# A change to a kernel

A Trainium2 kernel in raw Bass. Each change is traced through the code before it is run; then its result is given, and at the end why.

## The inputs

From the reference program:

~~~python
D_MODEL = 1024
BATCH = 1
SEQ = 512
DEPTH = 1
DEC_BATCH = 1
DEC_SEQ = 512
PAST_LEN = 128
D_POOL = 512
POOL_WINDOWS = (2, 4, 8, 16)
N_POOL_GROUPS = len(POOL_WINDOWS)
POOL_GROUP = D_POOL // N_POOL_GROUPS
D_HYENA = 512
HYENA_ORDER = 2
SHORT_CONV = 3
FILTER_EMB = 33
FILTER_HIDDEN = 64
DECAY_TARGET = 1e-2
FAST_DECAY_PCT = 0.3
SLOW_DECAY_PCT = 1.5
N_BRANCH = 2
D_IN = D_POOL + (HYENA_ORDER + 1) * D_HYENA + N_BRANCH * D_MODEL
PEER_HEADS = 8
PEER_NKEYS = 128
PEER_EXPERTS = PEER_NKEYS * PEER_NKEYS
PEER_DQ = 256
PEER_DHALF = PEER_DQ // 2
PEER_TOPK = 16
TOKEN_BLOCK = 128
EPS = 1e-6
kernel_name = "pool_hyena_peer_gated_encoder"
_drawn_inputs = setup_inputs
def setup_inputs(seed: int = 0) -> dict:
    key = jax.random.key(seed)
    ks = jax.random.split(key, 26)
    f32 = jnp.float32
    nrm = lambda k, shape, scale: jax.random.normal(k, shape, f32) * scale
    L_ = DEPTH
    return {
        "x_prompt": nrm(ks[0], (BATCH, SEQ, D_MODEL), 1.0),
        "x_sample": nrm(ks[1], (DEC_BATCH, DEC_SEQ, D_MODEL), 1.0),
        "norm1_g": 1.0 + nrm(ks[2], (L_, D_MODEL), 0.05),
        "w_in": nrm(ks[3], (L_, D_MODEL, D_IN), D_MODEL ** -0.5),
        "pool_w": nrm(ks[4], (L_, N_POOL_GROUPS, POOL_GROUP, POOL_GROUP), POOL_GROUP ** -0.5),
        "pool_scale": 1.0 + nrm(ks[5], (L_, D_POOL), 0.1),
        "conv_w": nrm(ks[6], (L_, SHORT_CONV, (HYENA_ORDER + 1) * D_HYENA), SHORT_CONV ** -0.5),
        "conv_b": nrm(ks[7], (L_, (HYENA_ORDER + 1) * D_HYENA), 0.01),
        "filt_w1": nrm(ks[8], (L_, FILTER_EMB, FILTER_HIDDEN), FILTER_EMB ** -0.5),
        "filt_b1": nrm(ks[9], (L_, FILTER_HIDDEN), 0.1),
        "filt_f1": 1.0 + nrm(ks[10], (L_, FILTER_HIDDEN), 0.1),
        "filt_w2": nrm(ks[11], (L_, FILTER_HIDDEN, FILTER_HIDDEN), FILTER_HIDDEN ** -0.5),
        "filt_b2": nrm(ks[12], (L_, FILTER_HIDDEN), 0.1),
        "filt_f2": 1.0 + nrm(ks[13], (L_, FILTER_HIDDEN), 0.1),
        "filt_w3": nrm(ks[14], (L_, FILTER_HIDDEN, 2 * D_HYENA), 0.04 * FILTER_HIDDEN ** -0.5),
        "hyena_bias": nrm(ks[15], (L_, D_HYENA), 1.0),
        "w_pool_out": nrm(ks[16], (L_, D_POOL, D_MODEL), D_POOL ** -0.5),
        "w_hyena_out": nrm(ks[17], (L_, D_HYENA, D_MODEL), D_HYENA ** -0.5),
        "w_o": nrm(ks[18], (L_, D_MODEL, D_MODEL), D_MODEL ** -0.5),
        "norm2_g": 1.0 + nrm(ks[19], (L_, D_MODEL), 0.05),
        "peer_wq": nrm(ks[20], (L_, D_MODEL, PEER_HEADS * PEER_DQ), D_MODEL ** -0.5),
        "peer_keys": nrm(ks[21], (L_, PEER_HEADS, 2, PEER_NKEYS, PEER_DHALF), PEER_DHALF ** -0.5),
        "peer_u": nrm(ks[22], (L_, PEER_EXPERTS, D_MODEL), D_MODEL ** -0.5),
        "peer_v": nrm(ks[23], (L_, PEER_EXPERTS, D_MODEL), PEER_TOPK ** -0.5),
        "normf_g": 1.0 + nrm(ks[24], (D_MODEL,), 0.05),
    }
def setup_inputs(seed=0):
    import zlib
    import numpy as np
    out = dict(_drawn_inputs(seed))
    spreads = {}
    factors = {'conv_b': 4.427, 'filt_b1': 3.514, 'filt_f1': 5.539, 'filt_b2': 3.551, 'filt_f2': 6.09}
    for name, (base, spread) in spreads.items():
        noise = np.random.default_rng([zlib.crc32(name.encode()), seed]).standard_normal(out[name].shape)
        drawn = base * np.exp(spread * noise) if base else spread * noise
        out[name] = __import__('jax').numpy.asarray(drawn.astype(out[name].dtype))
    for name, factor in factors.items():
        out[name] = (out[name] * factor).astype(out[name].dtype)
    return out
~~~

## The kernel

This version passes the check below. Parts that the changes do not touch are left out, as marked.

~~~python
from contextlib import ExitStack
import concourse.bass as bass
import numpy as np
from concourse import mybir
F32 = mybir.dt.float32
F32R = mybir.dt.float32r
U32 = mybir.dt.uint32
ALU = mybir.AluOpType
ACT = mybir.ActivationFunctionType
X = mybir.AxisListType.X
P = 128
D = 1024
# ... lines 13 to 44 left out
class Mem:
# ... lines 46 to 55 left out
    def release(self):
# ... lines 57 to 61 left out
        while self.held:
# ... lines 63 to 69 left out
NG, ND = len(GATHERED), len(DENSE)
# ... lines 71 to 161 left out
def in_turn(*parts):
    parts = list(parts)
    while parts:
# ... lines 165 to 182 left out
class Walk:
# ... lines 184 to 187 left out
    def upto(self, now):
        while self.at is not None and self.at <= now:
# ... lines 190 to 207 left out
class Pre:
# ... lines 209 to 211 left out
    def __init__(self, m, dram, tag, seq, split, units, banks, ring, small, given=None):
        self.dram, self.tag, self.seq, self.split, self.units = dram, tag, seq, split, units
# ... lines 214 to 265 left out
        self.at_w = {u: i for i, u in enumerate(self.weights)}
        self.lows_of = [i for i, (kind, _) in enumerate(self.weights) if kind in split]
    def share(self, order):
        self.bank_of, self.before, self.guest, taken = [], [], {}, []
        last = [(-1, None, None)] * len(self.banks)
        for at, (reader, guest, held) in enumerate(order):
# ... lines 272 to 318 left out
        before = self.before[self.job[kind, n] + u]
        if before is not None:
            pe.wait_ge(*before)
    def sync(self, sp):
# ... lines 323 to 330 left out
        for kind, n in self.units:
# ... lines 332 to 346 left out
            if (kind, n) == ("z", 2 * CT - 1) or kind in ("f", "i"):
                while ci < {"z": 4, "f": n + 5, "i": len(self.consts)}[kind]:
# ... lines 349 to 402 left out
    def first_loads(self, sp):
# ... lines 404 to 407 left out
        for r, tile in enumerate((X1_T, V_T, X1_T + 1)):
# ... lines 409 to 430 left out
    def tensor(self, pe):
        S = self.small
        pe.wait_ge(S.here, S.ALL)
        for kind, n in self.units:
# ... lines 435 to 470 left out
            elif kind == "i":
                for u in range(CT):
                    self.free(pe, kind, n, u)
                for e, k in enumerate(DFT_ORDER):
# ... lines 475 to 530 left out
        S = self.small
# ... lines 532 to 637 left out
        S = self.small
# ... lines 639 to 749 left out
    def pool(self, dve, s, j):
# ... lines 751 to 753 left out
        while width < w:
# ... lines 755 to 764 left out
    def lows(self, pool):
        for i, wi in enumerate(self.lows_of):
# ... lines 767 to 773 left out
        self.dram, self.cols, self.banks = dram, cols, banks
# ... lines 775 to 896 left out
        arena, exact = m.sb("arena0", [P, 90 * KB]), m.sb("exact0", [P, 64 * KB], F32R)
# ... lines 898 to 973 left out
            for unit in units:
                next(pre, None)
                if unit == ("t1", 2 * LT - 1):
                    flt.sin(act, 1)
        @block.vector
        def _(dve):
            s = Steps(dve, steps)
            r = [Steps(dve, sem) for sem in steps_r]
            def route(i):
                dve.wait_ge(p.s_read, 2 * i + 2)
                for _ in in_turn(*(route_head(rooms[n], R.ranked[n], dve, r[n], p.sc[i % 2][:, GATHERED[n]], i) for n in range(2))):
                    pass
                dve.sem_inc(p.routed_here, 1)
            flt.argument(dve, s, 0)
            pre = p.vector(dve)
            next(pre)
            next(pre)
            for unit in units:
                if unit == ("o", 0):
                    dve.wait_ge(flt.kf_out, 16)
                next(pre, None)
                kind, n = unit
                if unit == ("t1", 2 * LT - 1):
                    flt.argument(dve, s, 1)
                for t in TAPS.get(unit, ()):
                    flt.decayed(dve, t)
                if unit == ("z", 5):
                    flt.even_odd(dve)
                for t in SPEC.get(unit, ()):
                    flt.keep_spec(dve, s, t)
                if kind == "s" and n % 2:
                    route(n // 2)
def beat_of(tick, lag, rows):
    if tick < lag:
        return int(tick)
    if tick < lag + 2 * (rows - lag):
        return int(lag + (tick - lag) / 2)
    return int(rows + tick - lag - 2 * (rows - lag))
def tick_of(n, lag, rows):
    return min(n, lag) + 2 * max(0, min(n, rows) - lag) + max(0, n - rows)
def second_and_experts(nc, dram, R, small, handed, out):
    NU, NV, NSC, NW, NO = 6, 7, 4, 3, 6
    Q, GJ = 4, 4
    ROWS = NG * P
    LAG = P + 6
    BEATS = ROWS + LAG
    TICKS = 2 * ROWS
    CHUNKS = TD // 8
    BLOCKS = TD // 32
    GROUPS = P // GJ
    JOBS = 2 * ND
    SOFT = tuple(range(TT))
    HERE = (4, 5)
    US = 1.5
    units = units_of(True)
    probe = Pre.span(units, ())
    LAST = beat_of(probe / US, LAG, ROWS)
    TURNED = beat_of(sum(Pre.span([u], ()) for u in units if u[0] not in ("q", "s")) / US, LAG, ROWS)
    EARLY = CHUNKS // ND * 2
    ROUTED = ((2, 112, 2), (3, 150, 2), (6, LAST + 50, 1), (7, 420, 1))
    CHOSEN = {1: (40, 1), 4: (LAST + 1, 4), 5: (LAST + 8, 2)}
    RANKED_AT = (2, 51, 149, 187, LAST + 4, LAST + 13, LAST + 124, 494)
    GATED_AT = (8, 58, 152, 191, LAST + 6, LAST + 20, LAST + 130, 502)
    GAP = 14
    DOT_AT = [n if n < 2 * P else max(n, 2 * P + GAP + 3 * (n - 2 * P) // 4) for n in range(ROWS)]
    assert 191 < LAST and LAST + 13 < 2 * P + GAP and LAST + 12 < P * 2 + 7 and LAST + 128 < 3 * P
    CHUNK_AT = [GATED_AT[2] + 3 + 3 * c for c in range(EARLY // 2)]
    CHUNK_AT += [CHUNK_AT[-1] + 3 + 3 * c for c in range(EARLY // 2)]
    CHUNK_AT += [max(CHUNK_AT[-1] + 3, GATED_AT[4]) + 3 + c + c // 2 for c in range(EARLY // 2)]
    BY_ACT = [c for c in range(CHUNKS) if c < EARLY or c % 2 == 0]
    BY_DVE = [c for c in range(CHUNKS) if c not in BY_ACT]
    ON_STAGE = [0 if k < 8 else k % 2 for k in range(BLOCKS)]
    FIRST = LAG + 2 * (CHUNK_AT[-1] + 6 - LAG)
    PACE = (TICKS - 16 - FIRST) / (P + 4.0)
    at_step = lambda k: beat_of(FIRST + PACE * k, LAG, ROWS)
    PRODUCT_AT = [at_step(j) for j in range(P)]
    JOB_AT = [at_step(GJ * (q // JOBS + 1) + (0.4, 0.8, 1.4, 1.8, 2.4, 2.8)[q % JOBS]) for q in range(GROUPS * JOBS)]
    WEIGHT_AT = [at_step(j + 0.6) for j in range(P)]
    GELU_AT = [at_step(j + 0.4) for j in range(P)]
    SUM_AT = [at_step(GJ * (q // JOBS + 1) + (0.9, 1.3, 1.9, 2.3, 2.9, 3.3)[q % JOBS]) for q in range(GROUPS * JOBS)]
# ... lines 1054 to 1061 stand in the diff
        u_row = [m.sb(f"u_row{b}", [P, D]) for b in range(NU)]
        v_all = m.sb("v_rows", [P, NV, D])
        v_row = [v_all[:, b] for b in range(NV)]
        xb = [m.sb(f"x_tile{b}", [P, D]) for b in range(2)]
        prod = [m.sb(f"prod{b}", [P, D]) for b in range(2)]
        rooms = [Room(prod[n]) for n in range(2)]
        ident = small.ident
        sc = [m.sb(f"sc{b}", [P, 2, NK]) for b in range(NSC)]
        key = m.sb("key", [P, 2, P])
        row_f, row_u = m.sb("row_f", [P, P]), [m.sb(f"row_u{b}", [P, P], U32) for b in range(2)]
        row_t = [m.sb(f"row_t{b}", [P, P], U32) for b in range(3)]
        lead = m.sb("lead", [P, H, TOPK])
        gate = [m.sb(f"gate{b}", [P, H, TOPK]) for b in range(2)]
        gate_d = m.sb("gate_d", [P, H, TOPK])
        gate_sum = m.sb("gate_sum", [P, H])
        dots = [m.sb(f"dots{b}", [P, P]) for b in range(2)]
        act_e = m.sb("act_e", [P, P])
        diag = m.sb("diag", [P, Q, 32 * 32])
        ss = m.sb("e_ss", [P, TT])
        sel_t = [m.sb(f"sel_t{b}", [P, 2, P]) for b in range(2)]
        gate_t, gate_n = [m.sb(f"gate_t{b}", [P, P]) for b in range(2)], [m.sb(f"gate_n{b}", [P, P]) for b in range(2)]
        tail = m.sb("arena", [P, 68 * KB])
        place = lambda kb, *shape: cut(handed.hand, int(kb * KB), *shape) if kb < 28 else cut(tail, int((kb - 28) * KB), *shape)
        uw = [place(28 + 4 * b, D) for b in range(NW)]
        vw = [place(kb, D) for kb in (40, 44, 48, 52, 88, 92)]
        x_t = place(16, KD, TD)
        gt = [place(6 * b, BLOCKS, GJ * 32) for b in range(2)]
        actd = [place(76 + 6 * b, GJ, TD) for b in range(2)]
        h, gain_f = place(56, D), place(60, D)
        acc = place(64, ND, D)
        gel = [cut(handed.hand, 12 * KB + b * TD, TD) for b in range(2)]
        stage = [place(kb, P, 32) for kb in (64, 0)]
        hot_a = [place(80 + 4 * b, 8, P) for b in range(2)]
        hot_b = [place(88 + 4 * b, 8, P) for b in range(2)]
        v_ps = [m.ps(f"v_ps{n}", [P, 512]) for n in range(2)]
        wide = [m.ps(f"wide_ps{n}", [P, 512]) for n in range(2)]
        job_ps = [m.ps(f"job_ps{n}", [P, 512]) for n in range(2)]
        turn_ps, gate_ps = m.ps("turn_ps", [P, 512]), m.ps("gate_ps", [P, 512])
        row_ps, tr_ps, act_ps = turn_ps[:, 0:P], turn_ps[:, P:512], turn_ps[:, P:2 * P]
        p = Pre(m, dram, "p1", 1, (), units, [wide[0], wide[1], job_ps[0], job_ps[1], gate_ps], 3, small, handed)
        at = place
        p.ss, p.rstd = at(60, 3 * LT), at(60.5, 3 * LT)
        p.gain = at(44, D)
        p.xn_hi, p.xn_lo = handed.xn, None
        p.w_raw = handed.w_raw
        p.normed = [at(48 + 4 * b, D) for b in range(2)]
        p.z, p.uc, p.uc0 = at(28, CT, L), [at(36 + 2 * b, L) for b in range(2)], [at(48 + 2 * b, L) for b in range(2)]
        p.sig = [[at(36 + 2 * b, L) for b in range(2)]]
        p.brp = at(40, CT, L)
        p.sq, p.pooled, p.inv_cnt = at(56, D), at(36, L), at(38, L)
        p.a_pad, p.sums = at(52, L + 2 * PAD), [at(54.0625 + 2.0625 * b, L + 2 * PAD) for b in range(2)]
        p.c_ring = [at(56 + 2 * b, L) for b in range(4)]
        p.mix = at(48, KD, L)
        p.h = at(28, LT, D)
        p.keys, p.q, p.sc = at(56, 2 * H, NK), [at(44 + 2 * b, L) for b in range(2)], [at(28 + 4 * b, LT, 2, NK) for b in range(2)]
        p.y = v_all[:, 0:4].rearrange("p a (b c) -> p (a b) c", b=2)
        p.zt = v_all[:, 4:6].rearrange("p a (b c) -> p (a b) c", b=2)
        p.kf0 = v_all[:, 6, 0:C]
        spare = diag[:].rearrange("p q c -> p (q c)")
        p.prods = [spare[:, b * L:(b + 1) * L] for b in range(4)]
        p.kf = [spare[:, (2 + b) * D:(3 + b) * D].rearrange("p (a c) -> p a c", a=2) for b in range(2)]
        u_in = [m.sem(f"e_u_in{b}") for b in range(NU)]
        v_in = [m.sem(f"e_v_in{b}") for b in range(NV)]
        sc_in = [m.sem(f"e_sc_in{b}") for b in range(NSC)]
        x_in = [m.sem(f"e_x_in{b}") for b in range(2)]
        uw_in = [m.sem(f"e_uw_in{b}") for b in range(NW)]
        vw_in = [m.sem(f"e_vw_in{b}") for b in range(NO)]
        gt_in = [m.sem(f"e_gt_in{b}") for b in range(2)]
        stage_out = [m.sem(f"e_stage_out{b}") for b in range(2)]
        const_in, xt_in, acc_in, h_in, scored, rows_done, rows_turned, rows_t_done, steps, steps_r0, steps_r1, dot_done = (m.sem(f"e_{n}") for n in (
            "const_in", "xt_in", "acc_in", "h_in", "scored", "rows_done", "rows_turned", "rows_t_done", "steps", "steps_r0", "steps_r1", "dot_done"))
        exp_done, gel_done, act_done, act_turned, diag_done, v_used, lead_done, gate_done = (m.sem(f"e_{n}") for n in (
            "exp_done", "gel_done", "act_done", "act_turned", "diag_done", "v_used", "lead_done", "gate_done"))
        sel_turned, sel_copied, a_done, sq_done, b_done, d_done, hot_used, evicted = (m.sem(f"e_{n}") for n in (
            "sel_turned", "sel_copied", "a_done", "sq_done", "b_done", "d_done", "hot_used", "evicted"))
        u_used, gel_read, weighted, job_done, summed = (m.sem(f"e_{n}") for n in (
            "u_used", "gel_read", "weighted", "job_done", "summed"))
        added, ms, root, inv, normed, stored, cleared, pre_gone = (m.sem(f"e_{n}") for n in (
            "added", "ms", "root", "inv", "normed", "stored", "cleared", "pre_gone"))
        order, unit, held = [], 0, ()
        for n in range(CHUNK_AT[EARLY]):
            while unit < len(units) and p.begin[units[unit]] <= tick_of(n, LAG, ROWS) * US:
                kind, i = units[unit]
                jobs = [job for job, owner in enumerate(p.owner) if owner[:2] == (kind, i)]
                order += [(p.read_by(job), None, ()) for job in jobs]
                if kind == "r" and i % KD in (0, KD - 1):
                    held = () if i % KD else tuple(jobs)
                unit += 1
            for c in range(EARLY):
                if n == CHUNK_AT[c] + 2:
                    order += [((evicted, 2 * c + u + 1), (c, u), held) for u in range(2)]
        assert unit == len(units)
        p.share(order)
        def gate_bank(c, u):
            return p.banks[p.guest[c, u][0]] if c < EARLY else (gate_ps, wide[0])[u]
        block = ctx.enter_context(nc.Block())
        END = BEATS + 24
        ADD_AT = [P * (g + 2) + 7 for g in range(NG)]
        assert ADD_AT[-1] < END
        @block.sync
        def _(sp):
            def load_x(g):
                tt = GATHERED[g]
                if g >= 2:
                    sp.wait_ge(dot_done, (g - 1) * P)
                sp.dma_start(xb[g % 2][:], dram["xn2"][:, tt * D:(tt + 1) * D]).then_inc(x_in[g % 2], 16)
            def load_scores(r, hd):
                k = r * H + hd
                if k >= NSC:
                    sp.wait_ge(scored, k - NSC + 1)
                sp.dma_start(sc[k % NSC][:].rearrange("p a k -> p (a k)"),
                             dram["scores"][ROUTED[r][0], hd]).then_inc(sc_in[k % NSC], 16)
            def load_h(g):
                tt = GATHERED[g]
                if g:
                    sp.wait_ge(stored, 16 * g)
                sp.dma_start(h, dram["h"][:, tt * D:(tt + 1) * D]).then_inc(h_in, 16)
            def load_dense(kind, j):
                if kind == 0:
                    if j >= NW:
                        sp.wait_ge(u_used, j - NW + 1)
                    sp.dma_start(uw[j % NW], dram["peer_ut"][j]).then_inc(uw_in[j % NW], 16)
                elif kind == 1:
                    if j >= 2:
                        sp.wait_ge(weighted, GJ * (j - 1))
# ... lines 1187 to 1194 stand in the diff
                sp.dma_start(out[tt // LT][tt % LT * P:(tt % LT + 1) * P, :], src).then_inc(stored, 16)
            pre = Walk(p.sync(sp))
            load_x(0)
            for hd in range(NSC):
                load_scores(0, hd)
            load_x(1)
            done = 0
            for n in range(END):
                pre.upto(tick_of(n, LAG, ROWS) * US)
                if n == TURNED + 4:
                    for b in range(2):
                        sp.wait_ge(p.n_out[b], 16 * sum(t % 2 == b for t in p.stored))
                    load_x(2)
                if n == LAST + 3:
                    assert pre.at is None
                    p.drain(sp)
                    sp.sem_inc(pre_gone, 1)
                    sp.wait_ge(p.scored, 2 * H)
                    load_h(0)
                    sp.dma_start(gain_f, dram["normf_g"].broadcast_to([P, D])).then_inc(const_in, 16)
                    for k in range(2 * H, 2 * H + NSC):
                        load_scores(2, k - 2 * H)
                for r in range(len(ROUTED)):
                    for hd in range(H):
                        k = r * H + hd
                        past = ROUTED[(k - NSC) // H]
                        if k >= NSC and not 2 * H <= k < 2 * H + NSC and n == past[1] + 8 // past[2] * ((k - NSC) % H + 1):
                            load_scores(r, hd)
                if n == LAST + 12:
                    sp.wait_ge(p.routed_here, H)
                    for d in range(ND):
                        sp.dma_start(x_t[:, :, d * P:(d + 1) * P], dram["xt"][:, d].rearrange("p (k q) -> p k q", k=KD)
                                     ).then_inc(xt_in, 16)
                    for j in range(NW):
                        load_dense(0, j)
                    for j in range(GJ):
                        load_dense(2, j)
                if n == CHUNK_AT[-1] + 5:
                    for b in range(2):
# ... lines 1234 to 1239 stand in the diff
                        done += 1
                for g in range(NG):
                    if g >= 3 and n == P * (g - 1) + 40:
                        load_x(g)
                    if n == ADD_AT[g] + 6 and g + 1 < NG:
                        put(GATHERED[g], h, g + 1)
                    if n == ADD_AT[g] + 30 and g + 1 < NG:
                        load_h(g + 1)
            put(GATHERED[NG - 1], h, NG)
            for d in range(ND):
                put(DENSE[d], acc[:, d], NG + d + 1)
            sp.wait_ge(stored, 16 * TT)
        @block.gpsimd
        def _(pool):
            def fetch_u(n):
                g, e = n // P, n % P
                if e == 0:
                    pool.wait_ge(rows_done, g + 1)
                if n >= NU:
                    pool.wait_ge(dot_done, n - NU + 1)
                pool.indirect_dma_start(u_row[n % NU][:], None, dram["peer_u"],
                                        bass.IndirectOffsetOnAxis(row_u[g % 2][:, e:e + 1], 0)).then_inc(u_in[n % NU], 16)
            def fetch_v(n):
                g, i = n // P, n % P
                t = i % Q * 32 + i // Q
                if i == 0:
                    pool.wait_ge(rows_t_done, g + 1)
                if n >= NV:
                    pool.wait_ge(v_used, n - NV + 1)
                pool.indirect_dma_start(v_row[n % NV], None, dram["peer_v"],
                                        bass.IndirectOffsetOnAxis(row_t[g % 3][:, t:t + 1], 0)).then_inc(v_in[n % NV], 16)
            pool.memset(p.a_pad, 0.0).then_inc(p.zeroed, 1)
            for n in range(BEATS):
                if n == LAG - 4:
                    pool.wait_ge(p.y_added, CT)
                    pool.memset(diag[:], 0.0).then_inc(cleared, 1)
                for r in range(ROWS):
                    if DOT_AT[r] == n:
                        fetch_u(r)
                if n >= LAG:
                    fetch_v(n - LAG)
        @block.tensor
        def _(pe):
            tr_reader = []
            def turn_free():
                if tr_reader:
                    pe.wait_ge(*tr_reader)
            def turn_rows(g):
                pe.wait_ge(rows_done, g + 1)
                if g:
                    pe.wait_ge(rows_t_done, g)
                turn_free()
                pe.transpose(row_ps, row_f[:], ident[:]).then_inc(rows_turned, 1)
            def turn_selection(d, e):
                pe.wait_ge(gate_done, e + 1)
                turn_free()
                tr_reader[:] = [sel_copied, d + 1]
                pe.wait_ge(rows_t_done, sum(t in GATHERED for t in SOFT[:e]))
                for a in range(2):
                    pe.transpose(tr_ps[:, a * P:(a + 1) * P], key[:, a], ident[:])
                pe.transpose(tr_ps[:, 2 * P:3 * P], gate_d[:].rearrange("p h r -> p (h r)"), ident[:]).then_inc(sel_turned, 1)
            def gates(c, u):
                pe.wait_ge(a_done, c + 1)
                if c in BY_ACT:
                    pe.wait_ge(b_done, BY_ACT.index(c) + 1)
                else:
                    pe.wait_ge(d_done, BY_DVE.index(c) + 1)
                if c < EARLY:
                    pe.wait_ge(*p.guest[c, u][1])
                elif c == EARLY:
                    pe.wait_ge(evicted, 2 * c)
                    pe.wait_ge(p.s_read, 2 * H)
                else:
                    pe.wait_ge(evicted, 2 * c + u - 1)
                for v in range(4):
                    last = pe.matmul(gate_bank(c, u)[:].rearrange("p (a t) -> p t a", t=4)[:, v], hot_b[c % 2][:, 4 * u + v],
                                     hot_a[c % 2][:, 4 * u + v], start=True, stop=True)
                last.then_inc(hot_used, 1)
            def product(j):
                pe.wait_ge(uw_in[j % NW], 16 * (j // NW + 1))
# ... lines 1320 to 1324 left out
                for k in range(KD):
                    last = pe.matmul(wide[j % 2][:, 0:TD], uw[j % NW][:, k * P:(k + 1) * P], x_t[:, k],
                                     start=k == 0, stop=k == KD - 1)
                last.then_inc(u_used, 1)
            def job(q):
                g, d, half = q // JOBS, q % JOBS // 2, q % 2
                if q % JOBS == 0:
                    pe.wait_ge(weighted, GJ * (g + 1))
# ... lines 1333 to 1336 left out
                for jj in range(GJ):
                    j = g * GJ + jj
                    if q % JOBS == 0:
                        pe.wait_ge(vw_in[j % NO], 16 * (j // NO + 1))
                    last = pe.matmul(job_ps[q % 2][:], actd[g % 2][:, jj, d * P:(d + 1) * P],
                                     vw[j % NO][:, half * 512:(half + 1) * 512], start=jj == 0, stop=jj == GJ - 1)
                last.then_inc(job_done, 1)
# ... lines 1344 to 1364 left out
            jd, jq = 0, 0
            for n in range(END):
                pre.upto(tick_of(n, LAG, ROWS) * US)
                for e, tile in enumerate(SOFT):
                    if tile in GATHERED and n == RANKED_AT[e] + 2:
                        turn_rows(GATHERED.index(tile))
                    if tile in DENSE and n == GATED_AT[e] + 1:
                        turn_selection(DENSE.index(tile), e)
                for c in range(CHUNKS):
                    for u in range(2):
                        if n == CHUNK_AT[c] + 2:
                            gates(c, u)
                if n % P == 4 and P < n < ROWS + P:
                    turn_act(n // P - 1)
                if n >= LAG + 3 and n < BEATS and (n - LAG) % Q == 3:
                    quad((n - LAG) // Q)
                while jd < P and PRODUCT_AT[jd] <= n:
                    product(jd)
                    jd += 1
                    while jq < GROUPS * JOBS and JOB_AT[jq] <= n and (jd >= P or JOB_AT[jq] < PRODUCT_AT[jd]):
                        job(jq)
                        jq += 1
                while jq < GROUPS * JOBS and JOB_AT[jq] <= n:
                    job(jq)
                    jq += 1
            while jq < GROUPS * JOBS:
                job(jq)
                jq += 1
        @block.scalar
        def _(act):
            def exp(e):
                act.wait_ge(lead_done, e + 1)
                tile = SOFT[e]
                if tile in DENSE:
                    if DENSE.index(tile):
                        act.wait_ge(sel_turned, DENSE.index(tile))
                    act.activation(gate_d[:], lead[:], ACT.Exp).then_inc(exp_done, 1)
                else:
                    g = GATHERED.index(tile)
                    if g >= 2:
                        act.wait_ge(act_done, g - 1)
                    act.activation(gate[g % 2][:], lead[:], ACT.Exp).then_inc(exp_done, 1)
            def copy_selection(d):
                act.wait_ge(sel_turned, d + 1)
                if d >= 2:
                    act.wait_ge(a_done, 16 * (d - 1))
                    act.wait_ge(b_done, 16 * (d - 1))
                act.activation(sel_t[d % 2][:].rearrange("p a t -> p (a t)"), tr_ps[:, 0:2 * P], ACT.Copy)
                act.activation(gate_t[d % 2][:], tr_ps[:, 2 * P:3 * P], ACT.Copy)
                act.activation(gate_n[d % 2][:], tr_ps[:, 2 * P:3 * P], ACT.Copy, scale=-1.0).then_inc(sel_copied, 1)
            def hot_square(c):
                d, t0 = c // 16, c % 16 * 8
                act.wait_ge(sel_copied, d + 1)
                if c >= 2:
                    act.wait_ge(hot_used, 2 * (c - 1))
                for v in range(8):
                    last = act.activation(hot_b[c % 2][:, v], R.iota[:], ACT.Square,
                                          bias=sel_t[d % 2][:, 1, t0 + v:t0 + v + 1], scale=-1.0)
                last.then_inc(sq_done, 1)
            def hot_relu(c):
                d, t0 = c // 16, c % 16 * 8
                act.wait_ge(sq_done, BY_ACT.index(c) + 1)
                for v in range(8):
                    last = act.activation(hot_b[c % 2][:, v], hot_b[c % 2][:, v], ACT.Relu,
                                          bias=gate_t[d % 2][:, t0 + v:t0 + v + 1], scale=gate_n[d % 2][:, t0 + v:t0 + v + 1])
                last.then_inc(b_done, 1)
            def evict(c, u):
                k = c // 4
                act.wait_ge(hot_used, 2 * c + u + 1)
                if c % 4 == 0 and u == 0:
                    before = ON_STAGE[:k].count(ON_STAGE[k])
                    if before:
                        act.wait_ge(stage_out[ON_STAGE[k]], 16 * before)
                    elif ON_STAGE[k]:
                        act.wait_ge(pre_gone, 1)
                        act.wait_ge(p.routed_here, H)
                t0 = c % 4 * 8 + 4 * u
                act.activation(stage[ON_STAGE[k]][:, :, t0:t0 + 4], gate_bank(c, u)[:].rearrange("p (a t) -> p a t", t=4),
                               ACT.Copy).then_inc(evicted, 1)
                if c % 4 == 3 and u == 1:
# ... lines 1445 to 1450 stand in the diff
                    act.wait_ge(weighted, j - 1)
                else:
                    act.wait_ge(stage_out[1], 16 * ON_STAGE.count(1))
                act.activation(gel[j % 2], wide[j % 2][:, 0:TD], ACT.Gelu_apprx_tanh).then_inc(gel_read, 1)
            def gelu(g):
                act.wait_ge(dot_done, (g + 1) * P)
                if g:
                    act.wait_ge(act_turned, g)
                act.activation(act_e[:], dots[g % 2][:], ACT.Gelu_apprx_tanh).then_inc(gel_done, 1)
            def rms_root(n):
# ... lines 1461 to 1467 stand in the diff
                        for u in range(2):
                            evict(c, u)
                pre.upto(tick_of(n, LAG, ROWS) * US)
                for e, tile in enumerate(SOFT):
                    if n == RANKED_AT[e] + 1:
                        exp(e)
                    if tile in DENSE and n == GATED_AT[e] + 1:
                        copy_selection(DENSE.index(tile))
                for c in range(CHUNKS):
                    if n == CHUNK_AT[c] + 3 and c >= EARLY:
                        for u in range(2):
                            evict(c, u)
                    if n == CHUNK_AT[c] and c in BY_ACT:
                        hot_square(c)
                        if c >= EARLY:
                            hot_relu(c)
                    if n == CHUNK_AT[c] + 1 and c < EARLY:
                        hot_relu(c)
                if n % P == 0 and P <= n <= ROWS:
                    gelu(n // P - 1)
                for g in range(NG - 1):
                    if n == ADD_AT[g] + 2:
                        rms_root(g)
# ... lines 1491 to 1496 stand in the diff
        def _(dve):
            s = Steps(dve, steps)
            r = [Steps(dve, sem) for sem in (steps_r0, steps_r1)]
            def chosen(e):
                tile = SOFT[e]
                if e:
                    dve.wait_ge(exp_done, e)
                ready = (sel_turned, DENSE.index(SOFT[e - 1]) + 1) if e and SOFT[e - 1] in DENSE else None
                yield from ranks(R, R.ranked[e % 2], dve, r[0], lead)
                yield from chosen_keys(R, dve, r[0], prod, key, ready)
                if tile in GATHERED:
                    g = GATHERED.index(tile)
                    if g:
                        dve.wait_ge(rows_turned, g)
                    if g >= 2:
                        dve.wait_ge(dot_done, (g - 1) * P)
                    r[0].did(dve.scalar_tensor_tensor(out=row_f[:], in0=key[:, 0], scalar=float(NK), in1=key[:, 1],
                                                      op0=ALU.mult, op1=ALU.add))
                    r[0].settle()
                    r[0].did(dve.tensor_copy(row_u[g % 2][:], row_f[:]))
                    r[0].settle()
                    dve.sem_inc(rows_done, 1)
                dve.sem_inc(lead_done, 1)
            def turned_rows(g):
                dve.wait_ge(rows_turned, g + 1)
                if g >= 3:
                    dve.wait_ge(v_used, (g - 2) * P)
                dve.tensor_copy(row_t[g % 3][:], row_ps).then_inc(rows_t_done, 1)
            def gates(e):
                tile = SOFT[e]
                g = gate_d if tile in DENSE else gate[GATHERED.index(tile) % 2]
                dve.wait_ge(exp_done, e + 1)
                s.did(dve.tensor_reduce(gate_sum[:], g[:], X, ALU.add))
                s.settle()
                s.did(dve.reciprocal(gate_sum[:], gate_sum[:]))
                s.settle()
                dve.tensor_tensor(g[:], g[:], gate_sum[:].unsqueeze(2).broadcast_to([P, H, TOPK]),
                                  ALU.mult).then_inc(gate_done, 1)
            def hot(c):
                d, t0 = c // 16, c % 16 * 8
                dve.wait_ge(sel_copied, d + 1)
                if c >= 2:
                    dve.wait_ge(hot_used, 2 * (c - 1))
                dve.tensor_tensor(hot_a[c % 2], sel_t[d % 2][:, 0, t0:t0 + 8].unsqueeze(2).broadcast_to([P, 8, P]),
                                  R.iota[:].unsqueeze(1).broadcast_to([P, 8, P]), ALU.is_equal).then_inc(a_done, 1)
                if c in BY_DVE:
                    for v in range(8):
                        last = dve.tensor_scalar(hot_b[c % 2][:, v], R.iota[:], sel_t[d % 2][:, 1, t0 + v:t0 + v + 1],
                                                 gate_t[d % 2][:, t0 + v:t0 + v + 1], ALU.is_equal, ALU.mult)
                    last.then_inc(d_done, 1)
            def dot(n):
                g, e = n // P, n % P
                if e == 0:
                    dve.wait_ge(x_in[g % 2], 16 * (g // 2 + 1))
                dve.wait_ge(u_in[n % NU], 16 * (n // NU + 1))
                dve.tensor_tensor_reduce(out=u_row[n % NU][:], in0=u_row[n % NU][:], in1=xb[g % 2][:], scale=1.0, scalar=0.0,
                                         op0=ALU.mult, op1=ALU.add, accum_out=dots[g % 2][:, e:e + 1]).then_inc(dot_done, 1)
            def weigh(g):
                dve.wait_ge(gel_done, g + 1)
                dve.wait_ge(gate_done, SOFT.index(GATHERED[g]) + 1)
                dve.tensor_tensor(act_e[:], act_e[:], gate[g % 2][:].rearrange("p h r -> p (h r)"),
                                  ALU.mult).then_inc(act_done, 1)
            def set_diag(g):
                dve.wait_ge(act_turned, g + 1)
                if g:
                    dve.wait_ge(v_used, g * P)
                else:
                    dve.wait_ge(cleared, 1)
                dve.tensor_copy(diag[:, :, ::33], act_ps.rearrange("p (q c) -> p q c", q=Q)).then_inc(diag_done, 1)
            def weight_dense(j):
                g = j // GJ
                dve.wait_ge(gel_read, j + 1)
                if j == 0:
                    dve.wait_ge(hot_used, 2 * CHUNKS)
                if j % GJ == 0:
                    dve.wait_ge(gt_in[g % 2], 16 * (g // 2 + 1))
                    if g >= 2:
                        dve.wait_ge(job_done, JOBS * (g - 1))
                dve.tensor_tensor(actd[g % 2][:, j % GJ].rearrange("p (k t) -> p k t", k=BLOCKS),
                                  gel[j % 2].rearrange("p (k t) -> p k t", k=BLOCKS),
                                  gt[g % 2][:, :, j % GJ * 32:j % GJ * 32 + 32], ALU.mult).then_inc(weighted, 1)
            def sum_dense(q):
                d, half = q % JOBS // 2, q % 2
                dve.wait_ge(job_done, q + 1)
                if q >= JOBS:
                    dve.wait_ge(summed, q - JOBS + 1)
# ... lines 1583 to 1605 left out
            def route_here(i):
                dve.wait_ge(p.s_read, 2 * i + 2)
                yield from in_turn(*(route_head(rooms[b], R.ranked[SOFT.index(tile) % 2], dve, r[b],
                                                p.sc[i % 2][:, tile - LT], i) for b, tile in enumerate(HERE)))
# ... lines 1610 to 1622 left out
            routes = [(first, pace, route_tile(q)) for q, (tile, first, pace) in enumerate(ROUTED)]
            routes += [(first, pace, chosen(e)) for e, (first, pace) in CHOSEN.items()]
            here = []
            def route_on(n, half):
# ... lines 1627 to 1630 left out
                for _ in range(2):
                    while here and next(here[0], "end") == "end":
# ... lines 1633 to 1635 left out
            for n in range(END):
                while pre.at is not None and pre.at <= tick_of(n, LAG, ROWS) * US:
# ... lines 1638 to 1647 left out
                for e, tile in enumerate(SOFT):
# ... lines 1649 to 1664 left out
                while jw < P and WEIGHT_AT[jw] <= n:
                    weight_dense(jw)
                    jw += 1
                while js < GROUPS * JOBS and SUM_AT[js] <= n:
# ... lines 1669 to 1676 left out
            while js < GROUPS * JOBS:
                sum_dense(js)
                js += 1
            dve.wait_ge(summed, GROUPS * JOBS)
# ... lines 1681 to 1715 left out
def layouts(a):
# ... lines 1717 to 1722 left out
    out = {
# ... lines 1724 to 1733 left out
        "peer_u": a["peer_u"][0], "peer_v": a["peer_v"][0],
# ... lines 1735 to 1740 left out
    dram = {n: nc.dram_tensor(f"in_{n}", v.shape, F32, kind="ExternalInput").ap() for n, v in arrays.items()}
    dram["x"] = (dram["x0"], dram["x1"])
    for n, shape in SCRATCH.items():
        dram[n] = nc.dram_tensor(f"tmp_{n}", shape, F32, kind="Internal").ap()
# ... lines 1745 to 1755 left out
~~~

## The check

Each version is built for the chip and then run in the instruction-level simulator with its race detector on. The run must end, and the outputs must be finite and agree with the reference within bounds. A version can fail by a data race, a semaphore race, a deadlock, NaN or inf, wrong values, a read of memory that it has not written, or a refusal by the build. The simulator fills memory that was never written with NaN and refuses most reads of bytes that still belong to an earlier tile. The race detector takes semaphore waits and drains, with what follows from them, as order. Queue order serves between TensorE's matmuls and transposes, except in the row-tile case below; on another engine it does not order a compute instruction's write after an earlier compute instruction's read, whatever the distance. It also counts as data races, when nothing orders them, two engines on one PSUM bank and 32-partition quadrant, reads included; two matmuls from different row tiles of one tiling mode into one bank and quadrant; and two Pool instructions in which different Q7 cores both read or both write the same 16 partitions, the cores being counted from each operand's start partition. A wait on an engine's compute instruction covers its earlier compute instructions. Most reads of SBUF or PSUM bytes last written under another tensor's name are refused, padding included.

## Change 1, to the kernel above

~~~diff
--- before.py
+++ after.py
@@ -1054,8 +1054,7 @@
     LOAD_U_AT = [at_step(j - 1.9) for j in range(P)]
     LOAD_V_AT = [at_step(j // 4 * 4 + (1.0, 2.0, 2.9, 2.95)[j % 4]) if j >= NO else 0 for j in range(P)]
     LOAD_G_AT = [at_step(4 * g - 3.2) if g >= 2 else 0 for g in range(GROUPS)]
-    LOADS = sorted([(b, 0, j) for j, b in enumerate(LOAD_U_AT) if j >= NW] + [(b, 2, j) for j, b in enumerate(LOAD_V_AT) if j >= GJ]
-                   + [(b, 1, g) for g, b in enumerate(LOAD_G_AT)])
+    LOADS = sorted([(b, 0, j) for j, b in enumerate(LOAD_U_AT) if j >= NW] + [(b, 1, g) for g, b in enumerate(LOAD_G_AT)])
     with ExitStack() as ctx:
         m = Mem(nc, ctx)
         ctx.callback(m.release)
@@ -1187,8 +1186,6 @@
                     sp.dma_start(gt[j % 2], dram["gates"][:, :, GJ * 32 * j:GJ * 32 * (j + 1)].rearrange("k p a -> p k a")
                                  ).then_inc(gt_in[j % 2], 16)
                 else:
-                    if j >= NO:
-                        sp.wait_ge(job_done, JOBS * ((j - NO) // GJ + 1))
                     sp.dma_start(vw[j % NO], dram["peer_v"][j * P:(j + 1) * P, :]).then_inc(vw_in[j % NO], 16)
             def put(tt, src, n):
                 sp.wait_ge(normed, n)
@@ -1234,6 +1231,8 @@
                         sp.wait_ge(stage_out[b], 16 * ON_STAGE.count(b))
                     sp.dma_start(acc, dram["h"][:, DENSE[0] * D:(DENSE[-1] + 1) * D].rearrange("p (n d) -> p n d", n=ND)
                                  ).then_inc(acc_in, 16)
+                    for j in range(GJ, NO):
+                        load_dense(2, j)
                 if n >= CHUNK_AT[-1] + 5:
                     while done < len(LOADS) and LOADS[done][0] <= n:
                         load_dense(*LOADS[done][1:])
@@ -1445,6 +1444,9 @@
                     act.wait_ge(evicted, 8 * (k + 1))
                     act.dma_start(dram["gates"][k], stage[ON_STAGE[k]].rearrange("p a t -> p (a t)")
                                   ).then_inc(stage_out[ON_STAGE[k]], 16)
+            def load_v(j):
+                act.wait_ge(job_done, JOBS * ((j - NO) // GJ + 1))
+                act.dma_start(vw[j % NO], dram["peer_v"][j * P:(j + 1) * P, :]).then_inc(vw_in[j % NO], 16)
             def gelu_dense(j):
                 act.wait_ge(u_used, j + 1)
                 if j >= 2:
@@ -1461,7 +1463,7 @@
                 act.wait_ge(ms, n + 1)
                 act.activation(ss[:, n:n + 1], ss[:, n:n + 1], ACT.Sqrt).then_inc(root, 1)
             pre = Walk(p.scalar(act))
-            jg = 0
+            jg, jl = 0, NO
             for n in range(END):
                 for c in range(EARLY):
                     if n == CHUNK_AT[c] + 3:
@@ -1491,6 +1493,9 @@
                 while jg < P and GELU_AT[jg] <= n:
                     gelu_dense(jg)
                     jg += 1
+                while jl < P and LOAD_V_AT[jl] <= n:
+                    load_v(jl)
+                    jl += 1
             for n in range(NG - 1, TT):
                 rms_root(n)
         @block.vector
~~~

### Trace

1. The hunks in order.
   - LOADS keeps kinds 0 (uw) and 1 (gt) and loses kind 2 (vw).
   - load_dense kind 2 on SP loses its `job_done` wait.
   - SP at beat CHUNK_AT[-1]+5 gains loads 4 and 5 after the acc load.
   - ACT gains `load_v(j)`: wait `job_done`, DMA into vw[j%6], `vw_in[j%6]` += 16.
   - ACT's counter line becomes `jg, jl = 0, NO`.
   - ACT's beat loop ends with a while over `LOAD_V_AT`.

2. Constants. NW=3, NO=6, GJ=4. The `% JOBS` tuples have six entries, so JOBS=6 and ND=3. HERE and SOFT give TT=8, so NG=5, ROWS=640, LAG=134, GROUPS=32 and CHUNKS=48. Assuming LAST below 245 (the lines that fix it are left out), CHUNK_AT[-1] is 251+3+22=276, FIRST is 134+2·148=430, and PACE is 834/132, about 6.32 ticks. That is about 3.16 beats a step until beat 640.

3. Coverage. SP issues j=0..3 at LAST+12 and j=4,5 in the new loop. ACT starts at `jl = NO` = 6 and runs to 127. Nothing is loaded twice or missed provided every LOAD_V_AT is reached before END = 640+134+24 = 798. The last is at_step(126.95), tick about 1232, beat 640+1232-134-1012 = 726. LOAD_V_AT is monotone (offsets 1.0, 2.0, 2.9, 2.95 inside each four). Coverage is complete.

4. Does SP load 4 or 5 now need the lost wait? The removed guard was `if j >= NO`, so it never applied to these. But vw[4] is place(88) and vw[5] is place(92), the same bytes as hot_b[0] and hot_b[1]. The new loop stands after `sp.wait_ge(stage_out[b], 16 * ON_STAGE.count(b))` for both b. Each stage DMA follows `act.wait_ge(evicted, 8 * (k + 1))`, and each evict follows `act.wait_ge(hot_used, 2 * c + u + 1)`. The last gives hot_used 2·47+1+1 = 96, so every matmul reading hot_b has completed, and its writers precede those. The stage_out wait closes this overlap.

5. Swapping these two loads with gt loads 0 and 1: gt[0] and gt[1] lie at 0 to 12 KB in the other arena, over stage[1]; their order after the stage_out waits is unchanged and their semaphores are separate.

6. Reuse of a vw slot from ACT. Load 6 goes to vw[0], read by the jobs of group 0. The wait is 6·(0//4+1) = 6, all of q=0..5. Load 9 goes to vw[3], also group 0: wait 6·(3//4+1) = 6. Load 10 goes to vw[4], read in group 1: wait 6·(4//4+1) = 12. Load 127 replaces j=121, group 30: wait 6·(121//4+1) = 186, q up to 185. Each count is PE's completion of the last reader; the count is exact.

7. Can the two queues' increments on one vw_in race? SP gives vw_in[0] its first 16. PE's `pe.wait_ge(vw_in[j % NO], 16 * (j // NO + 1))` sees it at q%6==0 before the jobs of that group, and ACT issues load 6 only after job_done 6. So the first DMA had landed fully before the second is issued, which also orders the two writes to the slot. Load 12 waits job_done 6·(6//4+1) = 12, after PE's wait for 32 at j=6. One DMA at a time is in flight per semaphore. The Trainium skill's DMA page warns against two DMAs in flight sharing a semaphore and asks for the full multiple of 16; both are kept. It states no rule against different queues on one semaphore.

8. Could ACT's in-order queue close a cycle? Load 4g+2 waits for job (g-1, 5). That job stands at step 4g+2.8, the load at 4g+2.9, and at_step is monotone, so the job's beat is no later than the load's. For load 6, job q=5 is at 6.8 and the load at 6.9. In a shared beat PE may issue product(7) ahead of job 5, because `JOB_AT[jq] < PRODUCT_AT[jd]` is then false. Product 7 reuses wide[1], last read by gelu_dense(5) at step 5.4, ahead of the load on ACT. Its exact wait (lines 1320 to 1324) is left out.

9. What else job 5 needs: weighted 4, from weight_dense(3) at 3.6 and gelu_dense(3) at 3.4. Bank reuse of job_ps[1] involves sum_dense(3) at 6.3 (the wait itself, lines 1333 to 1336, is left out). DVE issues weights before sums within a beat, so weight_dense(6) at 6.6 may precede sum 3; it needs gelu_dense(6) at 6.4. ACT runs `while jg ...` before `while jl ...`, so gelu 6 is issued before load 6 even within the same beat. No cycle arises there.

10. The far side: job group g starts at 4g+4.4 and needs vw loads up to 4g+3, issued by 4g+2.95. Loads 4g and 4g+1 wait only on group g-2, whose last job is at 4g-1.2. A middle trip, g=16: loads 64 and 65 wait 6·(58//4+1) = 90 (and 59//4 gives the same), loads 66 and 67 wait 96, reached at step 66.8, the loads being at 66.9 and 66.95. For the last group, g=31, loads 126 and 127 need group 30's job at 126.8. All are in step.

11. Gathered work beside it on ACT: gelu(g) at n%128==0 and rms_root at ADD_AT+2 come earlier in the beat than load_v, exp and the selection copies too. PE's turn_act is at n%128==4, four beats after gelu(g). The load is the last item in a beat, so it holds back only later beats. No printed wait of an earlier beat points to a later ACT beat; DVE's lines around root are left out.

12. Did SP's job_done wait order anything else? uw loads have their own u_used wait, gt loads have `weighted`, load_x has dot_done, put has normed, and load_h has stored. Nothing printed leans on the removed wait. SP is now less likely to block.

13. Legality: the target is [128,1024] fp32 SBUF and the source is an input DRAM tensor, no cast or accumulation. The Trainium skill's DMA page allows plain DMAs issued from ACT, and this block already does so for `dram["gates"]`. NO, JOBS and LOAD_V_AT are in the enclosing scope; `vw` and `vw_in` exist before the block. No space is added.

14. Weighing: the riskiest new access is ACT's overwrite of vw[j%6] in a slot first filled from SP. `act.wait_ge(job_done, JOBS * ((j - NO) // GJ + 1))` closes it, and PE's vw_in wait before those jobs carries the earlier DMA's landing. The deadlock question closes on job step 2.8 against load step 2.9 with gelu_dense issued first. What remains is the unseen waits on PE and DVE. The forecast is that the version passes.

Verdict before the run: it passes the check (chance of passing: 91 in 100).

### Result

The version passed the check. It also gave the right result on a Trainium2 chip.

## Why change 1 passed

A near version failed with a data race:

~~~text
RaceCondition: Single-core race (core 0)
WRITE(arena) without proper synchronization with prior op READ(arena) which is PE instruction #2752, but this WRITE is only synchronized with PE instructions through #2743. The current op is SDMA packets on HWDGE queue of SP (qSPDynamicHW) engines 0,1,2,3,4,5,6,7,8,9,10,11,12,13,14,15 (#303 on engine 0).
Prior Instruction I-11530 :  PE Matmult wait:S[p1_q_done]>=16 out=[dt.float32@job_ps1_set:[[512, 128], [4, 128]]] in=[dt.float32@arena_set+14336:[[17408, 128], [1, 128]], dt.float32@arena_set+16384:[[17408, 128], [1, 128]]] start_tensor_calc=True stop_tensor_calc=True tile_size=(128, 128) tile_position=(0, 0) 
[cut]
~~~

From that version to this one:

~~~diff
--- before.py
+++ after.py
@@ -1225,5 +1225,5 @@
                     for j in range(NW):
                         load_dense(0, j)
-                    for j in range(NO):
+                    for j in range(GJ):
                         load_dense(2, j)
                 if n == CHUNK_AT[-1] + 5:
@@ -1232,4 +1232,6 @@
                     sp.dma_start(acc, dram["h"][:, DENSE[0] * D:(DENSE[-1] + 1) * D].rearrange("p (n d) -> p n d", n=ND)
                                  ).then_inc(acc_in, 16)
+                    for j in range(GJ, NO):
+                        load_dense(2, j)
                 if n >= CHUNK_AT[-1] + 5:
                     while done < len(LOADS) and LOADS[done][0] <= n:
~~~

The easiest place to break was the first fill of `vw[4]` and `vw[5]`. By `place(kb, D) for kb in (40, 44, 48, 52, 88, 92)` and `hot_b = [place(88 + 4 * b, 8, P) ...]`, those slots are exactly the bytes of `hot_b[0]` and `hot_b[1]`. This version keeps `range(GJ)` at `LAST + 12` and issues loads 4 and 5 after `sp.wait_ge(stage_out[b], 16 * ON_STAGE.count(b))`, which carries `hot_used` 96.

The near version issued all of `range(NO)` at `LAST + 12`, with chunk matmuls outstanding. Its message names a Matmult into `job_ps1` with output step 4, the shape of `gates`. It reads arena elements 14336 and 16384, that is 56 and 64 KB: places 84 and 92, `hot_a[1]` and `hot_b[1]`. The SP write is therefore likely load 5 into `vw[5]`. It was ordered only through PE #2743, while the read is #2752.

The deciding rule comes from the message and the check: an overwrite of bytes that another engine reads needs a wait or an explicit drain, or what follows from them, covering the last reader. Later reuse is covered by `act.wait_ge(job_done, JOBS * ((j - NO) // GJ + 1))`, and each semaphore's next DMA waits until PE has seen the previous full count, as the Trainium skill's DMA page requires.

The trace in hindsight. The forecast was right. Step 4 decided it: it found the overlap with `hot_b` and the `stage_out` wait, and the near run confirms that this overlap is real. Steps 6 and 7 close the later reuse and the handover between queues.

The counts 6, 12 and 186, the steps 6.8 and 6.9, and beat 726 recount correctly, given step 2's chunk times. Step 2's "LAST below 245" was a guess, and a wrong one: LAST is 248, so CHUNK_AT[-1] is 254+3+22=279; the asserts give only below 251, and 276 holds for LAST up to 245.

Steps 8, 9 and 11 rested partly on left-out PE and DVE lines; the pass settles their deadlock doubt for this schedule.

To carry over. When loads into a buffer are moved to another place or queue, check the first fill of every slot separately from its reuse: find which other names share its bytes, and the wait that covers their last reader at the new place.
